# Reordering the vector engine's work inside an expert step: row transposes one step ahead instead of two, index work moved forward, output evacuation moved back

A Trainium2 kernel in raw Bass, reviewed for correctness before it was run.

## The reference

~~~python
import math
import jax, jax.numpy as jnp
from jax import lax
import numpy as np
D_MODEL = 1024
BATCH = 1
SEQ = 512
DEPTH = 1
DEC_BATCH = 8
DEC_SEQ = 8
PAST_LEN = 4096
PAGE_SIZE = 128
PLE_DIM = 256
MIX_WIDTH = D_MODEL
MLSTM_WIDTH = MIX_WIDTH // 2
MLSTM_HEADS = 4
MLSTM_DH = MLSTM_WIDTH // MLSTM_HEADS
MLSTM_CHUNK = 64
POOL_WIDTH = MIX_WIDTH - MLSTM_WIDTH
POOL_WINDOWS = (2, 4, 8, 16)
POOL_GROUPS = len(POOL_WINDOWS)
POOL_GDIM = POOL_WIDTH // POOL_GROUPS
POOL_BUF = max(POOL_WINDOWS) - 1
IN_COLS = 4 * MLSTM_WIDTH + 2 * MLSTM_HEADS + POOL_WIDTH
N_EXPERTS = 64
TOP_K = 8
N_EXPERT_GROUPS = 8
TOPK_GROUPS = 4
EXPERT_FF = 256
SHARED_FF = 256
ROUTED_SCALE = 2.5
MOE_BLOCK = 1024
NORM_EPS = 1e-6
kernel_name = "hymba_mlstm_pool_moe_ple_step"
def _rmsnorm(x, g):
    xf = x.astype(jnp.float32)
    y = xf * lax.rsqrt(jnp.mean(xf * xf, axis=-1, keepdims=True) + NORM_EPS)
    return (y * g.astype(jnp.float32)).astype(x.dtype)
def _mlstm(q, k, v, i_pre, log_f, C0, n0, m0):
    B, H, T, DH = q.shape
    L = math.gcd(T, MLSTM_CHUNK)
    NC = T // L
    chunk4 = lambda t: t.reshape(B, H, NC, L, DH).transpose(2, 0, 1, 3, 4)
    chunk3 = lambda t: t.reshape(B, H, NC, L).transpose(2, 0, 1, 3)
    causal = jnp.tril(jnp.ones((L, L), dtype=bool))
    def step(carry, xs):
        C, n, m = carry
        qc, kc, vc, ic, fc = xs
        b = jnp.cumsum(fc, axis=-1)
        d = b[..., :, None] - b[..., None, :] + ic[..., None, :]
        d = jnp.where(causal, d, -jnp.inf)
        inter = b + m[..., None]
        m_t = jnp.maximum(inter, jnp.max(d, axis=-1))
        w_inter = jnp.exp(inter - m_t)
        s = jnp.einsum('bhtd,bhsd->bhts', qc, kc) * jnp.exp(d - m_t[..., None])
        num = w_inter[..., None] * jnp.einsum('bhtd,bhde->bhte', qc, C) + jnp.einsum('bhts,bhse->bhte', s, vc)
        nq = w_inter * jnp.einsum('bhtd,bhd->bht', qc, n) + jnp.sum(s, axis=-1)
        h = num / jnp.maximum(jnp.abs(nq), jnp.exp(-m_t))[..., None]
        b_last = b[..., -1]
        ls = b_last[..., None] - b + ic
        m_new = jnp.maximum(b_last + m, jnp.max(ls, axis=-1))
        fw = jnp.exp(b_last + m - m_new)
        iw = jnp.exp(ls - m_new[..., None])
        C_new = fw[..., None, None] * C + jnp.einsum('bhs,bhsd,bhse->bhde', iw, kc, vc)
        n_new = fw[..., None] * n + jnp.einsum('bhs,bhsd->bhd', iw, kc)
        return (C_new, n_new, m_new), h
    (C, n, m), hs = lax.scan(step, (C0, n0, m0),
                             (chunk4(q), chunk4(k), chunk4(v), chunk3(i_pre), chunk3(log_f)))
    h = hs.transpose(1, 0, 3, 2, 4).reshape(B, T, H, DH)
    return h, C, n, m
def _pool_mixer(u, buf, start_pos, w_pool, pool_scale):
    B, T, C = u.shape
    R = POOL_BUF
    ext = jnp.concatenate([buf, u], axis=1)
    cs = jnp.concatenate([jnp.zeros((B, 1, C), jnp.float32), jnp.cumsum(ext, axis=1)], axis=1)
    pos = start_pos + jnp.arange(T, dtype=jnp.int32)
    outs = []
    for g, w in enumerate(POOL_WINDOWS):
        sl = slice(g * POOL_GDIM, (g + 1) * POOL_GDIM)
        win_sum = cs[:, R + 1:R + 1 + T, sl] - cs[:, R + 1 - w:R + 1 - w + T, sl]
        cnt = jnp.minimum(pos + 1, w).astype(jnp.float32)
        outs.append(win_sum / cnt[None, :, None] - u[..., sl])
    pooled = jnp.stack(outs, axis=2)
    mixed = jnp.einsum('btgc,gcd->btgd', pooled, w_pool.astype(jnp.float32)).reshape(B, T, C)
    return mixed * pool_scale.astype(jnp.float32), ext[:, -R:]
def _moe(x, router_w, router_bias, ex_w1, ex_w3, ex_w2, sh_w1, sh_w3, sh_w2):
    N, D = x.shape
    E, G = N_EXPERTS, N_EXPERT_GROUPS
    scores = jax.nn.sigmoid(jnp.einsum('nd,de->ne', x.astype(jnp.float32), router_w.astype(jnp.float32)))
    biased = scores + router_bias.astype(jnp.float32)
    group_score = jnp.sum(lax.top_k(biased.reshape(N, G, E // G), 2)[0], axis=-1)
    _, gidx = lax.top_k(group_score, TOPK_GROUPS)
    gmask = jnp.sum(jax.nn.one_hot(gidx, G, dtype=jnp.float32), axis=1)
    emask = jnp.repeat(gmask, E // G, axis=1)
    _, eidx = lax.top_k(jnp.where(emask > 0, biased, -jnp.inf), TOP_K)
    sel = jnp.take_along_axis(scores, eidx, axis=-1)
    wts = sel / jnp.sum(sel, axis=-1, keepdims=True) * ROUTED_SCALE
    gates = jnp.sum(jax.nn.one_hot(eidx, E, dtype=jnp.float32) * wts[..., None], axis=1).astype(x.dtype)
    blk = math.gcd(N, MOE_BLOCK)
    def block(args):
        xb, gb = args
        hb = jax.nn.silu(jnp.einsum('nd,edf->nef', xb, ex_w1)) * jnp.einsum('nd,edf->nef', xb, ex_w3)
        return jnp.einsum('nef,efd->nd', hb * gb[..., None], ex_w2)
    routed = lax.map(block, (x.reshape(N // blk, blk, D), gates.reshape(N // blk, blk, E))).reshape(N, D)
    shared = jnp.einsum('nf,fd->nd', jax.nn.silu(x @ sh_w1) * (x @ sh_w3), sh_w2)
    return routed + shared
def _layer(x, p, C0, n0, m0, buf0, start_pos, norm_mix_g, w_in, b_igate, b_fgate, head_norm_g,
           w_pool, pool_scale, w_out, norm_ffn_g, router_w, router_bias, ex_w1, ex_w3, ex_w2,
           sh_w1, sh_w3, sh_w2, norm_ple_g, w_ple_gate, w_ple_proj):
    B, T, _ = x.shape
    H, DH, W = MLSTM_HEADS, MLSTM_DH, MLSTM_WIDTH
    f32 = jnp.float32
    h = _rmsnorm(x, norm_mix_g)
    z = jnp.einsum('btd,dc->btc', h, w_in).astype(f32)
    q, k, v, o = (z[..., i * W:(i + 1) * W] for i in range(4))
    g0 = 4 * W
    i_pre = z[..., g0:g0 + H] + b_igate.astype(f32)
    log_f = jax.nn.log_sigmoid(z[..., g0 + H:g0 + 2 * H] + b_fgate.astype(f32))
    u = z[..., g0 + 2 * H:]
    heads = lambda t: t.reshape(B, T, H, DH).transpose(0, 2, 1, 3)
    h_a, C, n, m = _mlstm(heads(q) * DH ** -0.5, heads(k), heads(v),
                          i_pre.transpose(0, 2, 1), log_f.transpose(0, 2, 1),
                          C0.astype(f32), n0.astype(f32), m0.astype(f32))
    h_a = h_a * lax.rsqrt(jnp.mean(h_a * h_a, axis=-1, keepdims=True) + NORM_EPS)
    h_a = h_a.reshape(B, T, W) * head_norm_g.astype(f32) * jax.nn.sigmoid(o)
    h_b, buf = _pool_mixer(u, buf0.astype(f32), start_pos, w_pool, pool_scale)
    mix = jnp.concatenate([h_a, h_b], axis=-1).astype(x.dtype)
    x = x + jnp.einsum('btc,cd->btd', mix, w_out)
    y = _moe(_rmsnorm(x, norm_ffn_g).reshape(B * T, -1), router_w, router_bias,
             ex_w1, ex_w3, ex_w2, sh_w1, sh_w3, sh_w2).reshape(B, T, -1)
    x = x + y
    gate = jax.nn.sigmoid(jnp.einsum('btd,de->bte', _rmsnorm(x, norm_ple_g), w_ple_gate))
    x = x + jnp.einsum('btp,pd->btd', p, w_ple_proj) * gate
    return x, C, n, m, buf
def setup_inputs(seed: int = 0) -> dict:
    key = jax.random.key(seed)
    ks = jax.random.split(key, 32)
    f32 = jnp.float32
    H, DH = MLSTM_HEADS, MLSTM_DH
    def nrm(k, shape, scale):
        return jax.random.normal(k, shape, f32) * scale
    def gain(k, shape):
        return 1.0 + 0.02 * jax.random.normal(k, shape, f32)
    return {
        "x_prompt": nrm(ks[0], (BATCH, SEQ, D_MODEL), 1.0),
        "x_sample": nrm(ks[1], (DEC_BATCH, DEC_SEQ, D_MODEL), 1.0),
        "p_prompt": nrm(ks[2], (DEPTH, BATCH, SEQ, PLE_DIM), 1.0),
        "p_sample": nrm(ks[3], (DEPTH, DEC_BATCH, DEC_SEQ, PLE_DIM), 1.0),
        "state_C": nrm(ks[4], (DEPTH, DEC_BATCH, H, DH, DH), DH ** -0.5),
        "state_n": nrm(ks[5], (DEPTH, DEC_BATCH, H, DH), 1.0),
        "state_m": nrm(ks[6], (DEPTH, DEC_BATCH, H), 1.0),
        "state_pool": nrm(ks[7], (DEPTH, DEC_BATCH, POOL_BUF, POOL_WIDTH), 1.0),
        "norm_mix_g": gain(ks[8], (DEPTH, D_MODEL)),
        "w_in": nrm(ks[9], (DEPTH, D_MODEL, IN_COLS), D_MODEL ** -0.5),
        "b_igate": nrm(ks[10], (DEPTH, H), 0.1),
        "b_fgate": jnp.linspace(3.0, 6.0, H, dtype=f32)[None, :] + nrm(ks[11], (DEPTH, H), 0.1),
        "head_norm_g": gain(ks[12], (DEPTH, MLSTM_WIDTH)),
        "w_pool": nrm(ks[13], (DEPTH, POOL_GROUPS, POOL_GDIM, POOL_GDIM), POOL_GDIM ** -0.5),
        "pool_scale": gain(ks[14], (DEPTH, POOL_WIDTH)),
        "w_out": nrm(ks[15], (DEPTH, MIX_WIDTH, D_MODEL), MIX_WIDTH ** -0.5),
        "norm_ffn_g": gain(ks[16], (DEPTH, D_MODEL)),
        "router_w": nrm(ks[17], (DEPTH, D_MODEL, N_EXPERTS), D_MODEL ** -0.5),
        "router_bias": nrm(ks[18], (DEPTH, N_EXPERTS), 0.01),
        "ex_w1": nrm(ks[19], (DEPTH, N_EXPERTS, D_MODEL, EXPERT_FF), D_MODEL ** -0.5),
        "ex_w3": nrm(ks[20], (DEPTH, N_EXPERTS, D_MODEL, EXPERT_FF), D_MODEL ** -0.5),
        "ex_w2": nrm(ks[21], (DEPTH, N_EXPERTS, EXPERT_FF, D_MODEL), EXPERT_FF ** -0.5),
        "sh_w1": nrm(ks[22], (DEPTH, D_MODEL, SHARED_FF), D_MODEL ** -0.5),
        "sh_w3": nrm(ks[23], (DEPTH, D_MODEL, SHARED_FF), D_MODEL ** -0.5),
        "sh_w2": nrm(ks[24], (DEPTH, SHARED_FF, D_MODEL), SHARED_FF ** -0.5),
        "norm_ple_g": gain(ks[25], (DEPTH, D_MODEL)),
        "w_ple_gate": nrm(ks[26], (DEPTH, D_MODEL, D_MODEL), D_MODEL ** -0.5),
        "w_ple_proj": nrm(ks[27], (DEPTH, PLE_DIM, D_MODEL), PLE_DIM ** -0.5),
        "final_norm_g": gain(ks[28], (D_MODEL,)),
    }
def reference(x_prompt, x_sample, p_prompt, p_sample, state_C, state_n, state_m, state_pool,
              norm_mix_g, w_in, b_igate, b_fgate, head_norm_g, w_pool, pool_scale, w_out,
              norm_ffn_g, router_w, router_bias, ex_w1, ex_w3, ex_w2, sh_w1, sh_w3, sh_w2,
              norm_ple_g, w_ple_gate, w_ple_proj, final_norm_g):
    f32 = jnp.float32
    H, DH = MLSTM_HEADS, MLSTM_DH
    B = x_prompt.shape[0]
    xp, xs = x_prompt, x_sample
    Cp, Np, Mp, Bp = [], [], [], []
    Cs, Ns, Ms, Bs = [], [], [], []
    for l in range(DEPTH):
        lw = (norm_mix_g[l], w_in[l], b_igate[l], b_fgate[l], head_norm_g[l], w_pool[l], pool_scale[l],
              w_out[l], norm_ffn_g[l], router_w[l], router_bias[l], ex_w1[l], ex_w3[l], ex_w2[l],
              sh_w1[l], sh_w3[l], sh_w2[l], norm_ple_g[l], w_ple_gate[l], w_ple_proj[l])
        xp, c, n, m, bf = _layer(xp, p_prompt[l], jnp.zeros((B, H, DH, DH), f32), jnp.zeros((B, H, DH), f32),
                                 jnp.zeros((B, H), f32), jnp.zeros((B, POOL_BUF, POOL_WIDTH), f32), 0, *lw)
        Cp.append(c); Np.append(n); Mp.append(m); Bp.append(bf)
        xs, c, n, m, bf = _layer(xs, p_sample[l], state_C[l], state_n[l], state_m[l], state_pool[l],
                                 PAST_LEN, *lw)
        Cs.append(c); Ns.append(n); Ms.append(m); Bs.append(bf)
    y_prompt = _rmsnorm(xp, final_norm_g)
    y_sample = _rmsnorm(xs, final_norm_g)
    return (y_prompt, y_sample, jnp.stack(Cp), jnp.stack(Np), jnp.stack(Mp), jnp.stack(Bp),
            jnp.stack(Cs), jnp.stack(Ns), jnp.stack(Ms), jnp.stack(Bs))
_drawn_inputs = setup_inputs
def setup_inputs(seed=0):
    import zlib
    import numpy as np
    out = dict(_drawn_inputs(seed))
    spreads = {}
    factors = {'norm_ple_g': 50.325, 'final_norm_g': 7.473}
    for name, (base, spread) in spreads.items():
        noise = np.random.default_rng([zlib.crc32(name.encode()), seed]).standard_normal(out[name].shape)
        drawn = base * np.exp(spread * noise) if base else spread * noise
        out[name] = __import__('jax').numpy.asarray(drawn.astype(out[name].dtype))
    for name, factor in factors.items():
        out[name] = (out[name] * factor).astype(out[name].dtype)
    return out
~~~

## The kernel before

This version passed the check below.

Parts that the change does not touch are left out, as marked.

~~~python
from contextlib import ExitStack
import concourse.bass as bass
from concourse import mybir
F32 = mybir.dt.float32
I32 = mybir.dt.int32
BF16 = mybir.dt.bfloat16
ALU = mybir.AluOpType
ACT = mybir.ActivationFunctionType
AX = mybir.AxisListType
P = 128
EPS = 1e-6
NEG = -1e30
FAR = 1 << 14
ROUTED_SCALE = 2.5
WINDOWS = (2, 4, 8, 16)
O_TURNS = (((0, 1), (0, 2)), ((0, 6), (0, 5), (0, 3), (0, 7)), ((0, 4), (1, 1), (1, 2), (1, 6)),
           ((1, 5), (1, 3), (1, 7), (1, 4)))
def psum_groups(NT, H, KH):
    g = [(("g1",), "v")]
    for i in range(NT):
        if i == 3:
            g += [(("q", 1, m), "s") for m in range(2)]
# ... lines 23 to 94 left out
def decoder_step(nc, x_prompt, x_sample, p_prompt, p_sample, state_C, state_n, state_m, state_pool,
# ... lines 96 to 100 left out
    _, SEQ, DM = x_prompt.shape
    NB, DS, _ = x_sample.shape
    H = state_C.shape[2]
    NE = ex_w1.shape[1]
    FF = ex_w1.shape[3]
    PLE = p_prompt.shape[3]
    R = state_pool.shape[2]
    NP_ = SEQ // P
    NT = NP_ + 1
    NS = NB * DS
    T = SEQ + NS
    TH = T // 2
    TAIL = tail_order(NT)
    KT = DM // P
    MW = H * P
    DE = P + 1
    ROWS = [P] * NP_ + [NS]
    SEGP = R + SEQ
    SEGS = R + DS
    EXT = SEGP + NB * SEGS
    NG = 8
    K = 8
    LANE = 32
    PASSES = -(-T // (3 * LANE))
    AHEAD = 6
    HALF = expert_steps("SPPPQPPPSQQ")
    HS = len(HALF)
    HP = NE // 2
    STEPS = 2 * HS
    DEPTH = 6
    FIXED = 5
    HOMES = [0, 1, 2, 3, 4, 0, 1, 3, 2, 4, 0, 3, 1, 2, 4, 3, 0, 1, 2, 4, 3, 1, 0, 2, 4, 1, 3, 0, 2, 1, 3, 4]
    LOADS = [HOMES.count(k) for k in range(5)]
    ENDS = {}
# ... lines 135 to 137 left out
    REFILL = {n: [] for n in range(HS)}
# ... lines 139 to 144 left out
    LANES = {"S": 4, "P": 3, "Q": 2}
    SHARED_ORDER = [0, 1, NP_, 2, 3]
    NY = 2 * NP_ + 1
    SECOND = {10: (0, 1, 2), 21: (3,), 22: (4, 5), 33: (6, 7, 8)}
    assert [n for j in sorted(SECOND) for n in SECOND[j]] == list(range(NY))
    TE = NE + 7
    assert (SEQ, NS, DM, H, NE, FF, PLE, R) == (512, 64, 1024, 4, 64, 256, 256, 15)
    STORES = 1 + 1 + NB + 2 + 1 + NB + 2
    BLK = [0]
# ... lines 154 to 156 left out
    with ctx:
        def sb(name, shape, dt=F32):
            return ctx.enter_context(nc.sbuf_tensor(name, shape, dt))
        def sem(name):
            return ctx.enter_context(nc.semaphore(name))
        def tok(i):
            return slice(P * i, P * i + ROWS[i])
        xs_dram = nc.dram_tensor("xs_dram", [T, DM], F32).ap()
        m_dram = nc.dram_tensor("m_dram", [H, SEQ], F32).ap()
        xs_quarter = xs_dram.rearrange("t (q n) -> (t q) n", q=4)
        y_dram = nc.dram_tensor("y_dram", [K * T + 2, DM], F32).ap()
# ... lines 168 to 204 left out
        ARENA = 25610
# ... lines 206 to 249 left out
        XS = [{"S1": tiles4(mixpj[:, 1152:1664]), "S2": tiles4(mixpj[:, 1664:2176]), "S3": xT[:, 0:4, P:2 * P],
# ... lines 251 to 256 left out
        SW = {"v": {"T1": tiles4(D[:, 0:1024])}, "o": {}}
# ... lines 258 to 297 left out
        WORDS = 2 * KT * FF
# ... lines 299 to 304 left out
        NC = 5 * NT
# ... lines 306 to 361 left out
        QS = NB * (NS + DS)
# ... lines 363 to 388 left out
        bank = [ctx.enter_context(nc.psum_tensor(f"bank{k}", [P, 512], F32)) for k in range(8)]
# ... lines 390 to 430 left out
        s_scatter = [sem("s_scatter0"), sem("s_scatter1")]
        (s_cols, s_inq, s_onehot, s_index, s_picked, s_gate, s_h, s_xgT, s_out1, s_silu, s_hT, s_out0,
         s_psel, s_mm1, s_pht, s_mm2) = (sem(n) for n in (
             "s_cols", "s_inq", "s_onehot", "s_index", "s_picked", "s_gate", "s_h", "s_xgT", "s_out1", "s_silu",
             "s_hT", "s_out0", "s_psel", "s_mm1", "s_pht", "s_mm2"))
        s_y8 = [[sem(f"s_y8_{b}{q}") for q in range(4)] for b in range(2)]
        s_pj, s_xsum, s_gt0 = sem("s_pj"), sem("s_xsum"), sem("s_gt0")
# ... lines 438 to 443 left out
        GROUPS = psum_groups(NT, H, KT)
        AT = {key: n for n, (key, _) in enumerate(GROUPS)}
        TAIL_AT = AT["pj", NT - 1, 0]
# ... lines 447 to 452 left out
        def free_bank(pe, *key):
            g = AT[key]
            if g >= 8:
                e, n = ORD[GROUPS[g - 8][0]]
                pe.wait_ge(drained[e], n)
            return bank[seat(g)]
        def full_bank(eng, *key):
            eng.wait_ge(filled, AT[key] + 1)
            return bank[seat(AT[key])]
        def after(eng, *key):
            eng.wait_ge(filled, AT[key] + 1)
# ... lines 464 to 471 left out
        CH = ["q", "k", "u", "v", "o", "wo0", "wo1", "gt0", "gt1"]
        wcol0 = {"q": 0, "k": MW, "v": 2 * MW, "o": 3 * MW, "u": 4 * MW + 2 * H}
        LAST = {"q": ("q", 4, 1), "k": ("k", 4, 1), "u": ("u", 4, 1), "v": ("v", 1, 4), "o": ("o", 1, 4),
                "wo0": ("wo", 4, 0), "wo1": ("wo", 4, 0)}
        def chunk(name):
            return ring[:, CH.index(name) % 2, :]
        def chunk_in(eng, name):
            c = CH.index(name)
            eng.wait_ge(s_ring[c % 2], 16 * (c // 2 + 1))
        PROJ = ("q", "k", "u")
        SUMS = [("q", s) for s in ("T1", "T2", "S1", "S2", "T3", "S3", "S4", "N4")]
        SUMS += [(name, s) for name in ("k", "u") for s in ("S1", "S2", "S3", "S4")]
        SUMS += [(name, s) for name in ("v", "o") for s in ("T1", "T2", "T4", "T3")]
        XPAIRS = [(0, "S1"), (0, "S2"), (0, "S3"), (1, "S1"), (1, "S2"), (1, "S3"), (1, "S4"), (0, "S4")]
        XPAIR_AT = {key: n + 1 for n, key in enumerate(XPAIRS)}
        SUM_AT = {key: n + 1 for n, key in enumerate(SUMS)}
# ... lines 488 to 491 left out
        def places(j):
            return [HP * (j // HS) + p for p in HALF[j % HS][1]]
        def turn_of(j):
            return HALF[j % HS][2]
        def joins(j):
            return kind(j) == "Q" or (kind(j) == "P" and turn_of(j) == 0)
        def depth(j):
            return j % STEPS % DEPTH
        def home(p):
            return HOMES[p % HP]
# ... lines 502 to 504 left out
        Y_BANKS = (0, 1, 3)
        SHARED = [0]
        for j in range(2 * STEPS):
            SHARED.append(SHARED[-1] + joins(j))
        def bc(dram_row, n=P):
# ... lines 510 to 512 left out
        def _(sp):
# ... lines 514 to 517 left out
            def load_chunk(name):
                c = CH.index(name)
                if c >= 2:
                    after(sp, *LAST["o" if name == "wo0" else CH[c - 2]])
# ... lines 522 to 643 left out
            sp.wait_ge(s_np, 1)
            passes = sp.value_load(np_i[0:1, 0:1], min_val=1, max_val=PASSES)
            def half_pass(done, place, stop):
                e = {}
                for n in range(HS + 1):
# ... lines 649 to 658 left out
                    for p in then:
                        load2(HOMES[p % HP], e[p])
            with sp.Fori(0, passes * 2 - 1) as h:
                half_pass(h * HS, lambda p: sp.snap((h * HP + p) % NE), HP + 5)
            more = sp.value_load(np_i[0:1, 1:2], min_val=0, max_val=PASSES - 1)
            half_pass(more * STEPS + HS, lambda p: HP + p, HP)
            sp.wait_ge(s_mm1, more * STEPS + (max(SECOND) + 1))
            for n in range(2):
                sp.dma_start(w_pj[:, :, n], w_ple_proj[0, :, 512 * n:512 * n + 512].rearrange("(c p) n -> p c n", p=P)
                             ).then_inc(s_pj, 16)
            final = {HOMES[p]: ENDS[p] + HS for p in range(HP)}
            sp.wait_ge(s_mm1, more * STEPS + (final[0] + 1))
            load_chunk("gt1")
            wgt = chunk("gt0").rearrange("p (c n) -> p c n", n=512)
            rows = w_ple_gate[0].rearrange("(c p) n -> p c n", p=P)[:, :, 0:512]
            for k in range(2):
                sp.wait_ge(s_mm2, more * STEPS + (final[k] + 1))
                sp.dma_start(wgt[:, 4 * k:4 * k + 4], rows[:, 4 * k:4 * k + 4]).then_inc(s_gt0, 16)
            for b in range(2):
                sp.wait_ge(s_scatter[b], passes * (STEPS // 2 * 16) + 16)
            yk = y_dram[0:K * T, :].rearrange("(t k) n -> t k n", k=K)
            ysample = y_dram[K * SEQ:K * T, :].rearrange("(p k) n -> p k n", k=4)
            for n in range(2):
                sp.dma_start(y8[0][:, 2 * n:2 * n + 2], ysample[:, 2 * n:2 * n + 2]).then_inc(s_ys[n], 16)
            for a, i in enumerate(TAIL):
# ... lines 684 to 690 left out
                if a == 1:
                    sp.wait_ge(s_mm2, passes * STEPS)
                    sp.dma_start(g_b[:, :], bc(final_norm_g)).then_inc(s_gb, 16)
            yout = [y_prompt[0, P * i:P * i + P, :] for i in range(NP_)] + [y_sample.rearrange("b t d -> (b t) d")]
# ... lines 695 to 704 left out
        def _(pool):
# ... lines 706 to 880 left out
            RANKS = {"S": FIXED - 1, "P": 4, "Q": NE - HP // 16 * 6}
# ... lines 882 to 905 left out
                if n:
                    after(pool, "shT", SHARED_ORDER[n - 1])
                pool.tensor_tensor(hh[0:r, :], hu[0:r, :], hs[0:r, :], ALU.mult).then_inc(s_hsh, 1)
            silu_product(0)
            silu_product(1)
            split(2, 2, NT, NE - FIXED, NE)
            split(2, 2, NT, 0, NE - FIXED)
            silu_product(2)
            for k in range(2):
                pool.wait_ge(s_xsd[k], 16 * (3 - k))
            def wait_on_its_own():
                pool.sem_inc(s_carried, 1)
            def gather(at, j):
                b, k = j % 2, depth(j)
                pool.wait_ge(s_index, at)
                wait_on_its_own()
                for a in range(4):
                    pool.indirect_dma_start(xg[b][:, 256 * a:256 * a + 256], None, xs_quarter,
                                            bass.IndirectOffsetOnAxis(slot[k][:, a:a + 1], 0),
                                            bounds_check=4 * T - 1, oob_is_err=False).then_inc(s_gather[b], 16)
            gather(1, 0)
            silu_product(3)
            gather(2, 1)
            pool.wait_ge(s_np, 1)
            passes = pool.value_load(np_i[0:1, 0:1], min_val=1, max_val=PASSES)
            with pool.Fori(0, passes, 1) as r:
                def scatter(base, j):
                    b = (j + 1) % 2
                    pool.wait_ge(s_out0, base + j)
                    pool.wait_ge(s_out1, base + j)
                    wait_on_its_own()
                    pool.indirect_dma_start(y_dram, bass.IndirectOffsetOnAxis(outrow[b][:, 0:1], 0),
                                            og[b], None, bounds_check=K * T - 1, oob_is_err=False
                                            ).then_inc(s_scatter[b], 16)
                def step(base, j, first=False):
                    pool.wait_ge(s_xgT, base + (j + 1))
                    gather(base + (j + 3), j + 2)
                    if not first:
                        scatter(base, j)
                for j in range(STEPS):
                    step(r * STEPS, j, j == 0)
                scatter(r * STEPS, STEPS)
            pool.wait_ge(s_xgT, passes * STEPS + 2)
            wait_on_its_own()
            for a, i in enumerate(TAIL):
                half_rms(a)
                if a >= 2:
                    final_rms(a - 2)
            final_rms(NT - 2)
            i = TAIL[NT - 1]
            pool.wait_ge(s_sqf, NT)
            link(pool.tensor_scalar(ss[:, i:i + 1], ss[:, i:i + 1], 1.0 / DM, EPS, ALU.mult, ALU.add))
            pool.wait_ge(s_sqf, NT + 1)
            link(pool.tensor_scalar(ssf[:, i:i + 1], ssf[:, i:i + 1], 1.0 / DM, ss[:, i:i + 1], ALU.mult, ALU.add))
            pool.tensor_tensor(rstdf[:, i:i + 1], ssf[:, i:i + 1], neg_half, ALU.pow).then_inc(s_rstdf, 1)
        @block.scalar
        def _(act):
            def square(i, n):
                r = ROWS[i]
                act.activation(junk[0:r, :], x[0:r, i, :], ACT.Square, accum_out=ss[0:r, i:i + 1]).then_inc(s_sq, 1)
                act.wait_ge(s_sq, n)
            for i in range(NT):
                act.wait_ge(s_x[i], 16)
                square(i, i + 1)
            def spread(n, t0, t1):
                b = full_bank(act, "rB", n)
                drain("s", act.copy(rB[:, t0:t1], b[:, 0:t1 - t0]), "rB", n)
            def keep(name):
                k = PROJ.index(name)
                for m in range(2):
                    b = full_bank(act, name, 1, m)
                    if k >= 2:
                        wait_drained(act, PROJ[k - 2], 3, m)
                    drain("s", act.copy(kept[k % 2][m], b[:, 0:TH]), name, 1, m)
            keep("q")
            spread(0, 0, SEQ)
            spread(1, SEQ, T)
            keep("k")
            act.wait_ge(s_abs, 1)
            act.activation(r_e, r_e, ACT.Exp, scale=-1.0).then_inc(act_step, 1)
            act.wait_ge(act_step, 1)
            act.activation(r_l, r_e, ACT.Ln, bias=1.0).then_inc(s_ln, 1)
            keep("u")
            act.wait_ge(s_mrow, 1)
            act.activation(em_row, m_row, ACT.Exp, scale=-1.0)
# ... lines 991 to 1139 left out
            act.wait_ge(s_np, 1)
            passes = act.value_load(np_i[0:1, 0:1], min_val=1, max_val=PASSES)
            act.wait_ge(s_h3, 1)
            with act.Fori(0, passes, 1) as r:
                def out(base, half, j):
                    b = (j + 1) % 2
                    act.wait_ge(s_mm2, base + j)
                    act.wait_ge(s_scatter[b], half + (j + 1) // 2 * 16)
                    act.copy(og[b][:, 0:512], bank[5][:, :]).then_inc(s_out0, 1)
                def step(base, half, r, j, first=False):
                    act.wait_ge(s_mm1, base + (j + 1))
                    act.activation(hs, bank[2][:, 0:FF], ACT.Silu).then_inc(s_silu, 1)
                    if not first:
                        out(base, half, j)
                    act.wait_ge(s_pht, base + (j + 1))
                    act.copy(hT, bank[4][:, 0:2 * P].rearrange("p (c t) -> p c t", t=P)).then_inc(s_hT, 1)
                    if first:
                        act.wait_ge(s_h3t, r + 1)
                        act.copy(hTs[3], bank[Y_BANKS[0]][:, 0:2 * P].rearrange("p (c t) -> p c t", t=P)
                                 ).then_inc(s_h3in, 1)
                for j in range(STEPS):
                    step(r * STEPS, r * (STEPS * 8), r, j, j == 0)
                out(r * STEPS, r * (STEPS * 8), STEPS)
            def square3(a):
                act.wait_ge(s_xsum, a + 1)
# ... lines 1165 to 1226 left out
        def _(dve):
# ... lines 1228 to 1332 left out
            def blocks(name, after_name, between=None):
                top = kept[PROJ.index(name) % 2]
                for m in range(2):
                    wait_drained(dve, name, 1, m)
# ... lines 1337 to 1792 left out
            def one_hots(base, mixed, j, own, common):
# ... lines 1794 to 1797 left out
                one_hot(base + (j + 1), j % 2, own, w, lanes).then_inc(s_onehot, 1)
            def index(at, k, b, t, done):
                got = b[:, 6 * t:6 * t + 24].rearrange("p (a c) -> p a c", c=6)
                dve.tensor_reduce(token[k % 2][:, :], got[:, :, 0:2], AX.X, ALU.add).then_inc(s_token, 1)
# ... lines 1802 to 1811 left out
            def first_index(j):
                index(j + 1, j, full_bank(dve, "pk", j), turn_of(j), lambda ins: drain("v", ins, "pk", j))
            def turned_rows(at, b):
                dve.wait_ge(s_gather[b], at)
                dve.transpose(xgT[b][:, :, :].rearrange("p c (a t) -> p a c t", t=32),
                              xg[b].rearrange("p (a t c) -> p a c t", c=KT, t=32)).then_inc(s_xgT, 1)
            heads = [NE - 1 - k for k in range(FIXED)]
            def table_of(es):
# ... lines 1820 to 1838 left out
            link(dve.tensor_tensor(hits, keys, ident[0:NE, 0:NE], ALU.mult))
            link(dve.tensor_reduce(key_col, hits, AX.X, ALU.add))
            link(dve.tensor_scalar(hits, keys, key_col, None, ALU.is_gt))
            link(dve.tensor_reduce(rank_col, hits, AX.X, ALU.add))
            dve.tensor_scalar(hits, rank_row, rank_col, None, ALU.is_equal).then_inc(s_order, 1)
            link(dve.tensor_scalar(place_i[:, :, others], t1_[:, :, others], -1.0, None, ALU.add))
            link(dve.tensor_single_scalar(quo_i[:, :, others], place_i[:, :, others], 5, ALU.arith_shift_right))
            dve.tensor_single_scalar(mod_i[:, :, others], place_i[:, :, others], 31, ALU.bitwise_and
                                     ).then_inc(s_quo, 1)
            b = full_bank(dve, "ord")
            dve.tensor_scalar(order[0:1, 0:NE], b[0:1, 0:NE], 0.25, None, ALU.add).then_inc(s_order, 1)
            drain("v", dve.tensor_scalar(np_k[:, :], b[0:1, NE:2 * NE], 0.25, None, ALU.add), "ord")
            one_hots(0, 0, 1, heads[1], heads[2])
            first_index(1)
            dve.wait_ge(s_table, 1)
            dve.wait_ge(s_split, 3)
            one_hots(0, 0, 2, heads[3], None)
            wait_drained(dve, "ord")
            dve.wait_ge(s_order, 2)
            link(dve.tensor_scalar(np_k[:, :], np_k[:, :], 6, 1023, ALU.arith_shift_right, ALU.bitwise_and))
            link(dve.tensor_copy(np_c[:, :], np_k[:, :]))
            link(dve.tensor_tensor(np_c[:, :], np_c[:, :], np_w[:, :], ALU.mult))
            link(dve.tensor_reduce(np_f[0:1, 3:4], np_c[:, :], AX.X, ALU.max))
            link(dve.tensor_tensor(np_f[0:1, 0:1], np_f[0:1, 0:1], np_f[0:1, 3:4], ALU.max))
            link(dve.tensor_scalar(np_f[0:1, 1:2], np_f[0:1, 0:1], -0.5, 1.0 / P, ALU.add, ALU.mult))
            link(dve.tensor_scalar(np_c[:, 0:PASSES - 1], iotaf[0:1, 1:PASSES], np_f[0:1, 1:2], None, ALU.is_lt))
            link(dve.tensor_reduce(np_f[0:1, 2:3], np_c[:, 0:PASSES - 1], AX.X, ALU.add))
            dve.tensor_copy(np_i[0:1, 1:2], np_f[0:1, 2:3])
            dve.tensor_scalar(np_i[0:1, 0:1], np_f[0:1, 2:3], 1.0, None, ALU.add).then_inc(s_np, 1)
            heads += [expert(k) for k in range(FIXED, AHEAD - 1)]
            turned_rows(64, 0)
            dve.wait_ge(s_silu_sh, NT)
            dve.tensor_tensor(h3, hu, hs, ALU.mult).then_inc(s_h3, 1)
            first_index(2)
            one_hots(0, 0, 3, heads[4], None)
            heads += [expert(AHEAD - 1)]
            for k in range(AHEAD):
                row = table[:, bass.ds(heads[k], 1), :]
                dve.tensor_copy(table[:, NE + k:NE + k + 1, 0:NT], row[:, :, 0:NT])
                dve.tensor_scalar(table[:, NE + k:NE + k + 1, NT:2 * NT], row[:, :, NT:2 * NT],
                                  (-4.0, -3.0, -3.0, -3.0, -3.0, -3.0)[k], None, ALU.add)
                dve.tensor_copy(table[:, NE + k:NE + k + 1, 2 * NT:NC], row[:, :, 2 * NT:NC])
            turned_rows(64, 1)
            dve.wait_ge(s_np, 1)
            passes = dve.value_load(np_i[0:1, 0:1], min_val=1, max_val=PASSES)
            with dve.Fori(0, passes, 1) as r:
                def out(base, half, j):
                    b = (j + 1) % 2
                    dve.wait_ge(s_mm2, base + j)
                    dve.wait_ge(s_scatter[b], half + (j + 1) // 2 * 16)
                    dve.tensor_copy(outrow[b][:, :], yrow[depth(j - 1)][:, :])
                    dve.tensor_copy(og[b][:, 512:DM], bank[6][:, :]).then_inc(s_out1, 1)
                def add_second(ys, n):
                    dve.wait_ge(s_yf, ys + (n + 1))
                    b = bank[Y_BANKS[n % 3]]
                    if n == 0:
                        parts = [(x[0:NS, NP_, 0:512], b[0:NS, :]), (x[0:NS, NP_, 512:DM], b[NS:2 * NS, :])]
                    else:
                        c = 512 * ((n - 1) % 2)
                        parts = [(x[:, (n - 1) // 2, c:c + 512], b[:, :])]
                    for into, y in parts:
                        ins = dve.scalar_tensor_tensor(out=into, in0=y, scalar=in_first[0:y.shape[0], :], in1=into,
                                                       op0=ALU.mult, op1=ALU.add)
                    ins.then_inc(s_yd, 1)
                def step(base, half, rows, mixed, ys, j, first=False):
                    dve.wait_ge(s_silu, base + (j + 1))
                    dve.scalar_tensor_tensor(out=hh, in0=bank[2][:, FF:2 * FF], scalar=gate[depth(j)][:, 0:1],
                                             in1=hs, op0=ALU.mult, op1=ALU.mult).then_inc(s_h, 1)
                    if not first:
                        out(base, half, j)
                    for n in SECOND.get(j, ()):
                        add_second(ys, n)
                    dve.wait_ge(s_psel, base + (j + 1))
                    index(base + (j + 4), depth(j + 3), bank[7], turn_of(j + 3), lambda ins: None)
                    turned_rows(rows + (j // 2 + 2) * 64, j % 2)
                    own, common = (places(j + 4) + [None])[0:2]
                    one_hots(base, mixed, j + 4, expert(own), expert(common) if joins(j + 4) else None)
                for j in range(STEPS):
                    step(r * STEPS, r * (STEPS * 8), r * (STEPS * 32), r * SHARED[STEPS], r * NY, j, j == 0)
                out(r * STEPS, r * (STEPS * 8), STEPS)
                dve.wait_ge(s_onehot, r * STEPS + (STEPS + 4))
                dve.tensor_scalar(iotaq[:, :], iotaq[:, :], 4.0, None, ALU.add).then_inc(s_place, 1)
                dve.tensor_scalar(iotam[:, :], iotam[:, :], 3.0, None, ALU.add).then_inc(s_place, 1)
                dve.tensor_scalar(iotar[:, :], iotar[:, :], 2.0, None, ALU.add).then_inc(s_place, 1)
                dve.wait_ge(s_yd, r * NY + NY)
                dve.memset(in_first, 0.0).then_inc(s_place, 1)
                dve.wait_ge(s_place, r * 4 + 4)
            dve.wait_ge(s_gather[0], passes * (STEPS * 32) + 64)
            dve.wait_ge(s_gather[1], passes * (STEPS * 32) + 64)
            dve.wait_ge(s_xgT, passes * STEPS + 2)
            def add_up(a):
                i = TAIL[a]
                r = ROWS[i]
                if i == NP_:
                    b = full_bank(dve, "ysum")
                    dve.tensor_tensor(x[0:r, i, 0:512], b[0:r, :], x[0:r, i, 0:512], ALU.add)
                    drain("v", dve.tensor_tensor(x[0:r, i, 512:DM], b[r:2 * r, :], x[0:r, i, 512:DM], ALU.add),
                          "ysum")
                    wait_drained(dve, "ysum")
                    dve.sem_inc(s_xsum, 1)
                    return
                y = y8[a % 2][0:r]
                if a == 1:
                    for q in range(4):
                        dve.wait_ge(s_y8[a][q], 16)
                        for k in (2 * q, 2 * q + 1):
                            ins = dve.tensor_tensor(x[0:r, i, :], y[:, k], x[0:r, i, :], ALU.add)
                            if k < K - 1:
                                link(ins)
                    ins.then_inc(s_xsum, 1)
                    return
                for q in range(1, 4):
                    for p in range(2 if q == 1 else 1):
                        dve.wait_ge(s_y8[a % 2][q - p], 16 * ((a + 1) // 2))
                    link(dve.tensor_tensor(y[:, 0:2], y[:, 0:2], y[:, 2 * q:2 * q + 2], ALU.add))
                link(dve.tensor_tensor(x[0:r, i, :], y[:, 0], x[0:r, i, :], ALU.add))
                dve.tensor_tensor(x[0:r, i, :], y[:, 1], x[0:r, i, :], ALU.add).then_inc(s_xsum, 1)
            def x3t(a):
                i = TAIL[a]
                r = ROWS[i]
                b = full_bank(dve, "x3T", i, 0)
                drain("v", dve.tensor_tensor(
                    xT[:, 0:4, tok(i)], b[:, :].rearrange("p (c t) -> p c t", t=P)[:, :, 0:r],
                    g3[:, 0:4].unsqueeze(2).to_broadcast([P, 4, r]), ALU.mult), "x3T", i, 0)
            def embed(a):
                i = TAIL[a]
                r = ROWS[i]
                wait_drained(dve, "gt", i, 1 if i < NP_ else 0)
                g = gsig[a % 2][0:r, :]
                link(dve.scalar_tensor_tensor(out=g, in0=g, scalar=1.0, in1=proj[0:r, i, :],
                                              op0=ALU.add, op1=ALU.mult))
                dve.scalar_tensor_tensor(out=x[0:r, i, :], in0=g, scalar=0.5, in1=x[0:r, i, :],
# ... lines 1971 to 2017 left out
        def _(pe):
# ... lines 2019 to 2053 left out
            def seven_products(name):
# ... lines 2055 to 2058 left out
                def product(n, lhs, rhs):
                    for m in range(2):
                        b = free_bank(pe, name, n, m)
                        reduce_over(b[:, 0:TH], lambda c: lhs[:, c, P * m:P * m + P], lambda c: rhs[:, c, :], 4
                                    ).then_inc(filled, 1)
                if name == "q":
# ... lines 2065 to 2102 left out
            def natural(key, i):
                b = free_bank(pe, key, i)
                w = chunk(key).rearrange("p (c n) -> p c n", n=512)
                if i == NP_:
                    two_lanes(b, sample, lambda c: w[:, c, 0:256], lambda c: w[:, c, 256:512], 256, KT
                              ).then_inc(filled, 1)
                    return
                reduce_over(b[0:ROWS[i], :], lambda c: xT[:, c, tok(i)], lambda c: w[:, c, :], KT
                            ).then_inc(filled, 1)
            def natural_product(name, pair, n):
# ... lines 2113 to 2125 left out
                b = free_bank(pe, name, pair, n)
                reduce_over(b[:, 0:256], lambda c: lhs[:, c, :], lambda c: rhs[:, c, :], 4).then_inc(filled, 1)
            def mix(j):
                pe.wait_ge(s_pooled, j + 1)
# ... lines 2130 to 2185 left out
            W = 2 * NS + NB
# ... lines 2187 to 2200 left out
            def prompt_state(h):
                wait_drained(pe, "kn", h)
                b = free_bank(pe, "Cp", h)
                reduce_over(b[:, 0:DE], lambda c: kw[:, h % 2, c, :], lambda c: v[:, c, h, :], NP_).then_inc(filled, 1)
            def turn_ha(i):
                pe.wait_ge(s_ha, i + 1)
# ... lines 2207 to 2220 left out
            def wo(i, n):
                if i == NP_:
                    b = free_bank(pe, "wo", i, 0)
                    w = [chunk(f"wo{n}").rearrange("p (c n) -> p c n", n=512) for n in range(2)]
                    two_lanes(b, lambda c: mixT[:, c, tok(i)], lambda c: w[0][:, c, :], lambda c: w[1][:, c, :],
                              512, KT).then_inc(filled, 1)
                    return
# ... lines 2228 to 2230 left out
                w = chunk(f"wo{n}").rearrange("p (c n) -> p c n", n=512)
                reduce_over(b[0:ROWS[i], :], lambda c: mixT[:, c, tok(i)], lambda c: w[:, c, :], KT
                            ).then_inc(filled, 1)
            def turn_x(i):
# ... lines 2235 to 2241 left out
            def router(i):
# ... lines 2243 to 2248 left out
                b = free_bank(pe, "r", i)
                reduce_over(b[0:r, 0:NE], lambda c: xT[:, c, tok(i)], lambda c: rw[:, c, :], KT).then_inc(filled, 1)
            def first(i, c0=0, c1=KT):
                r = ROWS[i]
                b = free_bank(pe, "sh", i)
                if i == NP_:
                    ins = two_lanes(b, sample, lambda c: sw13[:, 0, c, :], lambda c: sw13[:, 1, c, :], FF, KT,
                                    slice(c0, c1))
                    if c1 == KT:
# ... lines 2258 to 2263 left out
            def turn_h(i):
                r = ROWS[i]
                pe.wait_ge(s_hsh, SHARED_ORDER.index(i) + 1)
                b = free_bank(pe, "shT", i)
                for c in range(2):
# ... lines 2269 to 2329 left out
            pe.wait_ge(s_sh, 32)
            first(0, 0, 3)
            router(3)
            first(0, 3, 5)
            turn_x(4)
            first(0, 5, 6)
            router(4)
            first(0, 6, KT)
            first(1)
            turn_h(0)
            def positions():
# ... lines 2341 to 2347 left out
            def pick(at, b, out, j, common):
                t, w = turn_of(j), LANES[kind(j)]
                pe.wait_ge(s_onehot, at)
                for i in range(NT):
# ... lines 2352 to 2361 left out
            def first_pick(j):
                b = free_bank(pe, "pk", j)
                pick(j + 1, j % 2, b, j, j > 0).then_inc(filled, 1)
            first(NP_, 0, 3)
            positions()
            first(NP_, 3, KT)
            turn_h(1)
            first(2, 0, 5)
            first_pick(0)
            first(2, 5, KT)
            turn_h(NP_)
            pe.wait_ge(s_order, 1)
# ... lines 2374 to 2377 left out
            for i in range(NT):
# ... lines 2379 to 2382 left out
                ins.then_inc(filled, 1)
            first(3, 0, 2)
            first_pick(1)
            first(3, 2, KT)
            turn_h(2)
            first_pick(2)
            pe.wait_ge(s_np, 1)
            passes = pe.value_load(np_i[0:1, 0:1], min_val=1, max_val=PASSES)
            for key, _ in GROUPS[AT["pk", 2] - 7:AT["pk", 2] + 1]:
                if key not in (("pk", 2), ("sh", 3), ("shT", 2)):
                    wait_drained(pe, *key)
            with pe.Fori(0, passes, 1) as r:
                def lanes(j):
                    n = P * LANES[kind(j)] // 4
# ... lines 2397 to 2408 left out
                def mm2(base, r, j):
# ... lines 2410 to 2412 left out
                    for half in range(2):
                        n = slice(512 * half, 512 * half + 512)
                        for c in range(2):
                            ins = in_lanes(bank[5 + half], j, hT[:, c], lambda k: w2s[k][:, c, n], c == 0, c == 1)
                    ins.then_inc(s_mm2, 1)
                def second(ys, n):
                    if n >= 3:
                        pe.wait_ge(s_yd, ys + (n - 2))
                    else:
                        pe.wait_ge(s_sh2, 16)
                    b = bank[Y_BANKS[n % 3]]
                    if n == 0:
                        h = hTs[NP_]
                        two_lanes(b, lambda c: h[:, c], lambda c: sw2[:, c, 0:512], lambda c: sw2[:, c, 512:DM], 512, 2
                                  ).then_inc(s_yf, 1)
                        return
                    h, at = hTs[(n - 1) // 2], 512 * ((n - 1) % 2)
                    reduce_over(b[:, :], lambda c: h[:, c], lambda c: sw2[:, c, at:at + 512], 2).then_inc(s_yf, 1)
                def step(base, r, j):
                    b = j % 2
# ... lines 2433 to 2436 left out
                    for p in places(j):
                        pe.wait_ge(s_w13[home(p)], r * (LOADS[home(p)] * 64) + (loads_before(p) * 32 + 32))
                    pe.wait_ge(s_xgT, base + (j + 1))
                    for c in range(KT):
                        ins = in_lanes(bank[2], j, xgT[b][:, c], lambda k: w13[k][:, :, c, :], c == 0, c == KT - 1)
                    ins.then_inc(s_mm1, 1)
                    pe.wait_ge(s_gate, base + (j + 3))
                    pick(base + (j + 4), (j + 3) % 2, bank[7], j + 3, joins(j + 3) or j == 0).then_inc(s_psel, 1)
                    if j:
                        mm2(base, r, j - 1)
# ... lines 2447 to 2456 left out
                for j in range(STEPS):
                    if j == min(SECOND):
                        wait_drained(pe, "pk", 2)
                    step(r * STEPS, r, j)
                pe.wait_ge(s_out1, r * STEPS + (STEPS - 1))
                mm2(r * STEPS, r, STEPS - 1)
            def pj(i):
# ... lines 2464 to 2472 left out
            def pj_half(i, n):
                b = free_bank(pe, "pj", i, n)
                leave_loop(seat(AT["pj", i, n]))
                reduce_over(b[:, :], lambda c: pT(i)[:, c], lambda c: w_pj[:, c, n], 2).then_inc(filled, 1)
            def leave_loop(k):
                if k == 5:
                    pe.wait_ge(s_out0, passes * STEPS)
                if k == 6:
                    pe.wait_ge(s_out1, passes * STEPS)
                if k == 7:
                    pe.wait_ge(s_gate, passes * STEPS + 3)
            def ysum():
                y = y8[0]
# ... lines 2486 to 2499 left out
            def norm3(a):
# ... lines 2501 to 2505 left out
                for n in range(2):
# ... lines 2507 to 2510 left out
                    ins.then_inc(filled, 1)
            pe.wait_ge(s_yd, passes * NY)
            pe.wait_ge(s_pj, 32)
            wait_drained(pe, "pT", NT - 1)
# ... lines 2515 to 2525 left out
            w = [chunk(f"gt{n}").rearrange("p (c n) -> p c n", n=512) for n in range(2)]
            two_lanes(b, sample, lambda c: w[0][:, c, :], lambda c: w[1][:, c, :], 512, KT).then_inc(filled, 1)
            norm3(1)
            for a in range(1, NT):
# ... lines 2530 to 2539 left out
_INS = ["x_prompt", "x_sample", "p_prompt", "p_sample", "state_C", "state_n", "state_m", "state_pool",
# ... lines 2541 to 2543 left out
_OUTS = ["y_prompt", "y_sample", "C_prompt", "n_prompt", "m_prompt", "pool_prompt",
         "C_sample", "n_sample", "m_sample", "pool_sample"]
def kernel(**inputs):
# ... lines 2547 to 2552 left out
    for name in _INS:
        a = _np.ascontiguousarray(inputs[name])
        arrays[f"in_{name}"] = a
        args.append(nc.dram_tensor(f"in_{name}", a.shape, _mybir.dt.from_np(a.dtype), kind="ExternalInput").ap())
# ... lines 2557 to 2563 left out
    for name, shape in zip(_OUTS, shapes):
        args.append(nc.dram_tensor(f"out_{name}", shape, _mybir.dt.float32, kind="ExternalOutput").ap())
# ... lines 2566 to 2569 left out
~~~

## The change

The vector engine now transposes gathered rows one step ahead of the matmul that uses them, instead of two. The transpose before the loop for step 1 moves into step 0, and each later step `j` turns the rows of step `j + 1`. Picked indices are decoded as soon as `s_psel` allows, so the gathers get their slots early, and the copy of finished expert outputs follows. The final `s_xgT` waits drop from `+ 2` to `+ 1` to match.

~~~diff
--- before.py
+++ after.py
@@ -944,9 +944,9 @@
                         scatter(base, j)
                 for j in range(STEPS):
                     step(r * STEPS, j, j == 0)
                 scatter(r * STEPS, STEPS)
-            pool.wait_ge(s_xgT, passes * STEPS + 2)
+            pool.wait_ge(s_xgT, passes * STEPS + 1)
             wait_on_its_own()
             for a, i in enumerate(TAIL):
                 half_rms(a)
                 if a >= 2:
@@ -1877,9 +1877,8 @@
                 dve.tensor_copy(table[:, NE + k:NE + k + 1, 0:NT], row[:, :, 0:NT])
                 dve.tensor_scalar(table[:, NE + k:NE + k + 1, NT:2 * NT], row[:, :, NT:2 * NT],
                                   (-4.0, -3.0, -3.0, -3.0, -3.0, -3.0)[k], None, ALU.add)
                 dve.tensor_copy(table[:, NE + k:NE + k + 1, 2 * NT:NC], row[:, :, 2 * NT:NC])
-            turned_rows(64, 1)
             dve.wait_ge(s_np, 1)
             passes = dve.value_load(np_i[0:1, 0:1], min_val=1, max_val=PASSES)
             with dve.Fori(0, passes, 1) as r:
                 def out(base, half, j):
@@ -1903,15 +1902,17 @@
                 def step(base, half, rows, mixed, ys, j, first=False):
                     dve.wait_ge(s_silu, base + (j + 1))
                     dve.scalar_tensor_tensor(out=hh, in0=bank[2][:, FF:2 * FF], scalar=gate[depth(j)][:, 0:1],
                                              in1=hs, op0=ALU.mult, op1=ALU.mult).then_inc(s_h, 1)
+                    if first:
+                        turned_rows(rows + 64, 1)
+                    dve.wait_ge(s_psel, base + (j + 1))
+                    index(base + (j + 4), depth(j + 3), bank[7], turn_of(j + 3), lambda ins: None)
                     if not first:
+                        turned_rows(rows + ((j + 1) // 2 + 1) * 64, (j + 1) % 2)
                         out(base, half, j)
                     for n in SECOND.get(j, ()):
                         add_second(ys, n)
-                    dve.wait_ge(s_psel, base + (j + 1))
-                    index(base + (j + 4), depth(j + 3), bank[7], turn_of(j + 3), lambda ins: None)
-                    turned_rows(rows + (j // 2 + 2) * 64, j % 2)
                     own, common = (places(j + 4) + [None])[0:2]
                     one_hots(base, mixed, j + 4, expert(own), expert(common) if joins(j + 4) else None)
                 for j in range(STEPS):
                     step(r * STEPS, r * (STEPS * 8), r * (STEPS * 32), r * SHARED[STEPS], r * NY, j, j == 0)
@@ -1924,9 +1925,9 @@
                 dve.memset(in_first, 0.0).then_inc(s_place, 1)
                 dve.wait_ge(s_place, r * 4 + 4)
             dve.wait_ge(s_gather[0], passes * (STEPS * 32) + 64)
             dve.wait_ge(s_gather[1], passes * (STEPS * 32) + 64)
-            dve.wait_ge(s_xgT, passes * STEPS + 2)
+            dve.wait_ge(s_xgT, passes * STEPS + 1)
             def add_up(a):
                 i = TAIL[a]
                 r = ROWS[i]
                 if i == NP_:
~~~

## The check

The check is the build for the chip, then a run in the instruction-level simulator with its race detector on. The run must end, and the outputs must be finite and agree with the reference within bounds. The ways it can end:

A. it passes
B. a data race: two accesses to the same memory (SBUF, PSUM or DRAM) that nothing orders, a PSUM bank conflict among them
C. a semaphore race: a wait that different increments can meet, or an increment or clear that is not ordered with a wait and can change what the wait sees
D. deadlock or hang: instructions wait on each other for ever, whether the build finds the cycle, the simulator stops, or the run times out
E. NaN or inf turns up in an output or on the way
F. wrong values: finite, but they differ from the reference by more than the check allows
G. a read of memory that was never written or still holds another tile's data, or an access out of bounds
H. the build refuses the kernel: no space, an operand or instruction that the hardware rules do not allow, or a check of the builder such as low-precision accumulation
I. the chip stops the program with an error

## The review, before the run

**Transpose counts.** One transpose remains before the loop. Step 0 turns row set 1, and step `j` turns set `j + 1`, so `s_xgT` stands at `base + j + 2` after step `j`. PE in step `j + 1` waits for exactly that value. After a pass the count is `base + STEPS + 1`, which is the next base plus 1, and both tail waits agree.

**Step count.** The pattern "SPPPQPPPSQQ" has 2 S, 6 P and 3 Q groups. At 1, 4 and 2 experts per group that makes 32, which equals `HP`. At 1, 3 and 1 steps per group, HS = 23 and STEPS = 46. That fits `SECOND`, whose largest key is 33.

**Gather waits.** `rows + ((j + 1) // 2 + 1) * 64` gives 128 on buffer 0 at j = 1. At j = 45 it gives 24·64 = 1536 = 1472 + 64, again on buffer 0. Gather `j + 3` waits for the transpose of `j + 1`, so only one gather is in flight per semaphore. Safe.

**xgT reuse.** Step `j` writes `xgT[(j + 1) % 2]`, last read by the first matmul of step `j - 1`. `s_silu >= base + j + 1` follows the first matmul of step `j`. Safe.

**Deadlock.** The pick in step `j` needs the index and one-hots of DVE step `j - 1`. Gather `j + 1` needs the transpose of `j - 1`. `out(j)` needs `mm2(j - 1)`, which PE issues after the pick. No cycle found.

**Rings indexed by `depth`.** This place deserves the least trust. `depth(j)` is `j % STEPS % DEPTH` with DEPTH = 6, and 46 % 6 = 4. The ring is therefore not continuous across a pass: steps 42, 43, 44, 45 use entries 0, 1, 2, 3, and steps 46, 47, 48 use 0, 1, 2 again.

Step `j` calls `index(base + (j + 4), depth(j + 3), ...)`. `out` reads `yrow[depth(j - 1)]`. No other engine's loop body, as far as shown, fills `yrow`, so `index` must.

- j = 43: index writes entry depth(46) = 0; out reads depth(42) = 0.
- j = 44: index writes 1; out reads 1.
- j = 45: index writes 2; out reads 2.

Before the change, `out` ran ahead of `index`, so the old row numbers were copied to `outrow` first. Now `index` overwrites them first. The results of steps 42, 43 and 44 are scattered with the row numbers of the next pass's steps 0, 1 and 2. If the next pass is empty, those row numbers should be out of bounds and the scatter drops the rows. Parts of `y_dram` then stay unwritten and are later read into `y8`.

**What is reported first.** The read in `out` follows the new write on the same engine. Only waits on `s_gather`, `s_mm2` and `s_scatter` lie between them. None follows this step's index: `mm2(j - 1)` sits behind `s_gate >= base + j + 3`, which is the previous index.

The Trainium skill's VectorE page says that DRAIN does not make a same-engine read-after-write safe. The kernel puts `link` or a wait on its own semaphore at such places (`dve.wait_ge(s_place, r * 4 + 4)`), which suggests a strict detector. A race on `yrow[0]` at step 43 is the likely first report. If the detector let it through, NaN from unwritten `y_dram` rows or wrong sums would follow.

**Other `depth` rings.** `slot[0]` is rewritten at step 43; gather 42 was awaited by the transpose in step 41. `gate[0]` was last read in step 42, ordered through `s_h` and PE. Both safe.

**Lesser doubt.** The last gather, into `xg[1]`, used to finish before the final `out` and hence the final scatter. Now only DVE waits for it, after the loop. That matters only if SP's or Pool's tail buffers share its bytes, and it comes later than step 43.

Shapes, dtypes and space are unchanged.

A 4%, B 58%, C 1%, D 3%, E 15%, F 11%, G 7%, H 0.5%, I 0.5%.

Forecast: B.

## The result

The version failed with a data race.

~~~text
RaceCondition: Single-core race (core 0)
READ(yrow0) without proper synchronization with prior op WRITE(yrow0) which is DVE instruction #1181, but this READ is only synchronized with DVE instructions through #1179.
Prior Instruction I-7451 : DVE TensorScalarPtr wait:S[s_gate]>=R[DVE_tmp_7433] out=[dt.int32@yrow0_set:[[1, 128], [1, 1]]] in=[dt.float32@rowf0_set:[[1, 128], [1, 1]], 131072] op0=AluOpType.add reverse0=False op1=AluOpType.bypass reverse1=False apply_transpose=False is_tensor_scalar_addr=False is_scalar_tensor_tensor=False is_tensor_tensor_scan=False negate_second_output=False 
Current Instruction I-7460 : DVE TensorCopy wait:S[s_scatter0]>=R[DVE_tmp_7457] out=[dt.int32@outrow0_set:[[1, 128], [1, 1]]] in=[dt.int32@yrow0_set:[[1, 128], [1, 1]]] 
~~~

## The repair

A later version passed the same check. Against the failing version:

~~~diff
--- before.py
+++ after.py
@@ -121,19 +121,19 @@
     NG = 8
     K = 8
     LANE = 32
     PASSES = -(-T // (3 * LANE))
     AHEAD = 6
     HALF = expert_steps("SPPPQPPPSQQ")
     HS = len(HALF)
     HP = NE // 2
     STEPS = 2 * HS
-    DEPTH = 6
+    DEPTH = 8
     FIXED = 5
     HOMES = [0, 1, 2, 3, 4, 0, 1, 3, 2, 4, 0, 3, 1, 2, 4, 3, 0, 1, 2, 4, 3, 1, 0, 2, 4, 1, 3, 0, 2, 1, 3, 4]
     LOADS = [HOMES.count(k) for k in range(5)]
     ENDS = {}
     for n, (_, places, _) in enumerate(HALF):
         for p in places:
             ENDS[p] = n
     REFILL = {n: [] for n in range(HS)}
     holds = {HOMES[p]: p for p in range(5)}
~~~

## Why

**The fault.** The diff moves `index(base + (j + 4), depth(j + 3), ...)` ahead of `out(base, half, j)` in the vector engine's `step`. `index` fills the ring entry for step `j + 3`. `out` copies `yrow[depth(j - 1)]` into `outrow[b]`. The new order is safe only if `depth(j + 3)` and `depth(j - 1)` differ in every step.

Inside a pass they do differ, since the distance of 4 is not a multiple of `DEPTH = 6`. At the end of a pass they do not, because `depth` is `j % STEPS % DEPTH` and the ring restarts at 0. The pattern gives `HS` = 23 and `STEPS` = 46.

- Step 43: `index` writes entry 46 % 46 = 0, and `out` reads entry 42 % 6 = 0.
- Step 44: `index` writes 1, and `out` reads 43 % 6 = 1.
- Step 45: `index` writes 2, and `out` reads 44 % 6 = 2.

**How the message comes about.** It names a write of `yrow0` by DVE instruction #1181 and a read of `yrow0` by the copy into `outrow0`, synchronised only through #1179. Many odd steps read `yrow0` into `outrow0`, so the names alone do not fix the trip. In an ordinary step, however, the entry was written four steps earlier. PE's `pe.wait_ge(s_gate, base + (j + 3))` before its `s_psel` increment has already ordered that write. Only in steps 43 to 45 does the write come from the same step, and only step 43 uses entry 0.

In that step, the printed waits between write and read are on `s_gather`, `s_mm2` and `s_scatter`. None follows the new write: `mm2(base, r, j - 1)` stands behind `s_gate` of the previous index. Before the change, `out` read the entry first and `index` overwrote it afterwards, and that version passed.

The fault is more than a missing wait. By program order the row numbers of step 42 are replaced by those of ring step 46 before they are used. A wait between `index` and `out` would quiet the detector and make the wrong value certain.

**The repair.** The only changed line is `DEPTH = 8`. Now 46 % 46 % 8 = 0 while 42 % 8 = 2.

- Step 43 writes 0 and reads 2.
- Step 44 writes 1 and reads 3.
- Step 45 writes 2 and reads 4.
- The last `out` reads 45 % 8 = 5.

Entry 2 is overwritten in step 45, after its read in step 43. Entries 3, 4 and 5 are not rewritten until the next pass. Inside a pass a distance of 4 is no multiple of 8. This is a cure: each `out` reads an entry that was filled before the loop or at least three steps earlier, and that has not been overwritten since.

Seven entries would not do by the same arithmetic, since 42 is a multiple of 7 as well (not run).

Everything else in the change stays in the passing version: one transpose before the loop, the new `turned_rows` targets, the tail waits at `+ 1`, and `index` before `out`. The first three were no part of the fault, and `index` before `out` passes with a ring of eight. Putting `out` back ahead of `index` should also remove this collision (not run).

**Not settled.** The failing run stopped at the race, so what the outputs would have held is unknown. The body of `expert_steps` is not printed, so `HS` = 23 is inferred from the pattern. The body of `index` is only partly printed. That `yrow` is written there rests on the arithmetic and on the message. Steps 44 and 45 were not reported, and their collision is arithmetic only.

## On a chip

Harm is likely: in program order `index` replaces the row numbers before `out` copies them, so expert results would be scattered with another step's row numbers. The Trainium skill's VectorE page reports stale same-engine reads without a semaphore, but says one intervening DVE op removes them, and the transpose in `turned_rows` lies between here; the new, wrong numbers are thus what the copy would most likely see. This rests on the code and that page; no chip run is shown.

## The review in hindsight

The forecast was right, down to the buffer; the message names no step, but step 43 is the one that fits it. The deciding move was to ask whether the ring is continuous across a pass ("46 % 6 = 4. The ring is therefore not continuous across a pass") and then to list write and read entries for steps 43, 44 and 45. The second move was to show that no wait between them follows this step's `index`, with `mm2(j - 1)` behind the previous `s_gate`. Together these predict the reported pair.

There is one real flaw. The review cited the page's warning about same-engine reads without the page's limit that one intervening DVE op removes the stale read, though `turned_rows` puts a transpose between write and read. This did not affect the choice of letter.

The lesser doubt about the last gather into `xg[1]` came to nothing: the passing repair leaves those lines as they are.

## What to carry to other kernels

When a producer is moved ahead of a consumer in the same step, recompute which ring entry each touches, and do it for the last steps of a pass as well as for the steady state. An index such as `j % STEPS % DEPTH` jumps where `DEPTH` does not divide `STEPS`, so a distance that is safe inside the pass can become zero at the wrap. A larger ring helps only if the arithmetic at the wrap says so. Where the new write overwrites a value still needed, an added wait cannot restore it; a separate entry or the old order is needed.
